# A change to a kernel

A Trainium2 kernel in Tile for eight cores. Each change is traced through the code before it is run; then its result is given, and at the end why.

## The inputs

From the reference program:

~~~python
D_MODEL = 1024
BATCH = 1
SEQ = 1024
DEPTH = 1
MEM_LEN = 256
HG_HEADS = 4
HG_DK = 128
HG_DV = 128
HG_WIDTH = HG_HEADS * HG_DV
HG_CHUNK = 64
SG_GROUPS = 4
SG_DIM = 128
SG_WIDTH = SG_GROUPS * SG_DIM
SG_CHUNK = 128
MIX_WIDTH = HG_WIDTH + SG_WIDTH
IN_WIDTH = 4 * HG_WIDTH + 2 * SG_WIDTH
X_HEADS = 4
X_HEAD_DIM = D_MODEL // X_HEADS
D_FF = 2816
ALPHA = (2.0 * DEPTH) ** 0.25
BETA = (8.0 * DEPTH) ** -0.25
LN_EPS = 1e-5
kernel_name = "hybrid_hgrn2_sgu_macaron_deepnorm"
_drawn_inputs = setup_float32
def setup_float32(seed: int = 0) -> dict:
    key = jax.random.key(0)
    ks = iter(jax.random.split(key, 48))
    L = DEPTH
    def nrm(shape, scale):
        return jax.random.normal(next(ks), shape, jnp.float32) * scale
    def gain(shape):
        return 1.0 + nrm(shape, 0.05)
    def bias(shape):
        return nrm(shape, 0.01)
    d_in = D_MODEL ** -0.5
    f_in = D_FF ** -0.5
    return {
        "x": nrm((BATCH, SEQ, D_MODEL), 1.0),
        "mem": nrm((BATCH, MEM_LEN, D_MODEL), 1.0),
        "ffn1_w_gate": nrm((L, D_MODEL, D_FF), d_in),
        "ffn1_w_up": nrm((L, D_MODEL, D_FF), d_in),
        "ffn1_w_down": nrm((L, D_FF, D_MODEL), f_in * BETA),
        "ln1_g": gain((L, D_MODEL)),
        "ln1_b": bias((L, D_MODEL)),
        "w_in": nrm((L, D_MODEL, IN_WIDTH), d_in),
        "hg_lb_logits": nrm((DEPTH + 1, HG_HEADS, HG_DK), 0.5),
        "hg_norm_g": gain((L, HG_DV)),
        "sg_ln_g": gain((L, SG_GROUPS, SG_DIM)),
        "sg_ln_b": bias((L, SG_GROUPS, SG_DIM)),
        "sg_w_s": nrm((L, SG_GROUPS, SG_CHUNK, SG_CHUNK), SG_CHUNK ** -0.5),
        "sg_b_s": gain((L, SG_GROUPS, SG_CHUNK)),
        "w_out": nrm((L, MIX_WIDTH, D_MODEL), (MIX_WIDTH ** -0.5) * BETA),
        "ln2_g": gain((L, D_MODEL)),
        "ln2_b": bias((L, D_MODEL)),
        "mem_ln_g": gain((L, D_MODEL)),
        "mem_ln_b": bias((L, D_MODEL)),
        "xa_w_q": nrm((L, D_MODEL, D_MODEL), d_in),
        "xa_w_k": nrm((L, D_MODEL, D_MODEL), d_in),
        "xa_w_v": nrm((L, D_MODEL, D_MODEL), d_in * BETA),
        "xa_w_o": nrm((L, D_MODEL, D_MODEL), d_in * BETA),
        "ln3_g": gain((L, D_MODEL)),
        "ln3_b": bias((L, D_MODEL)),
        "ffn2_w_gate": nrm((L, D_MODEL, D_FF), d_in),
        "ffn2_w_up": nrm((L, D_MODEL, D_FF), d_in),
        "ffn2_w_down": nrm((L, D_FF, D_MODEL), f_in * BETA),
        "ln4_g": gain((L, D_MODEL)),
        "ln4_b": bias((L, D_MODEL)),
    }
def setup_float32(seed=0):
    import zlib
    import numpy as np
    out = dict(_drawn_inputs(seed))
    spreads = {}
    factors = {'ln1_b': 4.805,
     'hg_norm_g': 5.016,
     'sg_ln_g': 7.085,
     'sg_ln_b': 30.206,
     'sg_b_s': 5.238,
     'ln2_b': 5.637,
     'mem_ln_g': 8.0,
     'mem_ln_b': 41.0,
     'ln3_b': 5.657,
     'ln4_b': 5.86}
    for name, (base, spread) in spreads.items():
        noise = np.random.default_rng([zlib.crc32(name.encode()), seed]).standard_normal(out[name].shape)
        drawn = base * np.exp(spread * noise) if base else spread * noise
        out[name] = __import__('jax').numpy.asarray(drawn.astype(out[name].dtype))
    for name, factor in factors.items():
        out[name] = (out[name] * factor).astype(out[name].dtype)
    return out
def setup_inputs():
    return {k: jnp.asarray(v).astype(jnp.bfloat16) for k, v in setup_float32(0).items()}
~~~

## The kernel

This version passes the check below. Parts that the changes do not touch are left out, as marked.

~~~python
import numpy as np
from concourse import bass, mybir
from concourse.libnrt import PhysicalAddress, get_dma_mask_from_physical, logical_to_physical_core_id
F32 = mybir.dt.float32
BF16 = mybir.dt.bfloat16
U16 = mybir.dt.uint16
AF = mybir.ActivationFunctionType
OP = mybir.AluOpType
# ... lines 9 to 14 stand in the diff
EPS_R = EPS / (ALPHA * ALPHA)
BIG = 1e34
def input_shard_spec():
    tok2 = ("core_a", "core_b")
    all8 = ("core_a", "core_b", "hbm")
    return {
        "x": (None, tok2, None),
        "ffn1_w_gate": (None, None, "hbm"),
        "ffn1_w_up": (None, None, "hbm"),
        "ffn1_w_down": (None, "hbm", None),
        "xa_w_k": (None, None, all8),
        "xa_w_v": (None, None, all8),
    }
def kernel(tc, ins, outs):
    nc = tc.nc
    V, A, T, G, S = nc.vector, nc.scalar, nc.tensor, nc.gpsimd, nc.sync
    out = outs[0]
    before = np.zeros((8 * P, 8), np.float32)
    for c in range(8):
        before[c * P:(c + 1) * P, :c] = 1.0
    before_t = nc.inline_tensor(before)
    from contextlib import ExitStack
    with ExitStack() as st:
        cst = st.enter_context(tc.tile_pool(name="cst", bufs=1))
        wp = st.enter_context(tc.tile_pool(name="wp", bufs=10))
        act = st.enter_context(tc.tile_pool(name="act", bufs=1))
        rot = st.enter_context(tc.tile_pool(name="rot", bufs=2))
        pmm = st.enter_context(tc.tile_pool(name="pmm", bufs=4, space=bass.MemoryType.PSUM))
        py = st.enter_context(tc.tile_pool(name="py", bufs=1, space=bass.MemoryType.PSUM))
        ptr = st.enter_context(tc.tile_pool(name="ptr", bufs=2, space=bass.MemoryType.PSUM))
        def mm_bank(shape, dt=F32):
            return pmm.tile(shape, dt, tag="mm", name="mm")
        def tr_bank(shape):
# ... lines 48 to 53 stand in the diff
        kv_all = act.tile([P, 8, 512], BF16, name="kv_all")
        be_mine = act.tile([P, 4], F32, name="be_mine")
        be_all = act.tile([P, 8, 4], F32, name="be_all")
        st_mine = act.tile([P, 512], BF16, name="st_mine")
        st_all = act.tile([P, 8, 512], BF16, name="st_all")
        o_mine = act.tile([P, D], BF16, name="o_mine")
        o_all = act.tile([P, 2, 7, 512], BF16, name="o_all")
        cc = st.enter_context(tc.collective(
            replica_groups=[list(range(8))],
            shared_outs=[part_recv[:], kv_all[:], be_all[:], st_all[:], o_all[:]], sems=6))
        s_part, s_kv, s_be, s_st, s_o0, s_o1 = cc.sems
        region = [None]
        def order(*engines):
            if region[0] is not None:
                region[0].__exit__(None, None, None)
            region[0] = tc.manual_schedule(engines=set(engines)) if engines else None
            if engines:
                region[0].__enter__()
        PE, ACT, DVE, POOL = (mybir.EngineType.PE, mybir.EngineType.Activation, mybir.EngineType.DVE,
                              mybir.EngineType.Pool)
        order(PE)
        xin = [act.tile([P, D], BF16, tag="tmp", bufs=8, name="xin") for _ in range(2)]
        for b in range(2):
            S.dma_start(out=xin[b][:], in_=ins["x"][0, b * P:(b + 1) * P, :])
        pid_a = A.partition_id()
        pid_v = V.partition_id()
        issued, depth = [], [3]
        def load(out, in_):
            d = S.dma_start(out=out, in_=in_)
            if len(issued) >= depth[0]:
                tc.add_manual_dep(d.ins, issued[-depth[0]].ins.name, mybir.DependencyInfo(
                    mybir.DependencyClass.Sync, mybir.DependencyReason.DATA), reason="pace")
            issued.append(d)
        def wtile():
            return wp.tile([P, 4096], BF16, tag="w", name="w")
        wg, wu, wd = ins["ffn1_w_gate"], ins["ffn1_w_up"], ins["ffn1_w_down"]
        f1_gu = []
        for p in range(6):
            n = 256 if p < 5 else 128
# ... lines 93 to 100 stand in the diff
            tv = t[:].rearrange("p (b n) -> p b n", b=4)
            for b0 in range(0, nb, 2):
                b1 = min(b0 + 2, nb)
                load(out=tv[:, b0:b1, :],
                     in_=w[r0 + b0 * P:r0 + b1 * P, :].rearrange("(b p) n -> p b n", p=P))
            return tv
        def load_cols(w, c0, n):
            t = wtile()
            tv = t[:].rearrange("p (k n) -> p k n", k=KB)
            for k0 in (0, 4):
                load(out=tv[:, k0:k0 + 4, 0:n],
                     in_=w[k0 * P:(k0 + 4) * P, c0:c0 + n].rearrange("(k p) n -> p k n", p=P))
            return tv
        f1_d = [load_rows(wd[0], b * P, min(4, 11 - b)) for b in (0, 4, 8)]
        memt = act.tile([P, 2, D], BF16, tag="m6", name="memt")
        load(out=memt[:], in_=ins["mem"][0].rearrange("(b p) d -> p b d", p=P))
        wkv = wtile()
        wkvv = wkv[:].rearrange("p (four k n) -> p four k n", four=4, k=KB)
        for j, nm in enumerate(("xa_w_k", "xa_w_v")):
            load(out=wkvv[:, j], in_=ins[nm][0].rearrange("(k p) n -> p k n", p=P))
        sgw = act.tile([P, 4, P], BF16, name="sgw")
        load(out=sgw[:], in_=ins["sg_w_s"][0].rearrange("g t s -> t g s"))
# ... lines 123 to 129 left out
        w_g = load_cols(w_in, 1536, 512)
        w_o = [load_rows(ins["w_out"][0], b * 512, 4) for b in range(2)]
        w_xq = [load_cols(ins["xa_w_q"][0], b * 512, 512) for b in range(2)]
        w_xo = [load_rows(ins["xa_w_o"][0], b * 512, 4) for b in range(2)]
        ln4 = cst.tile([P, 2, D], BF16, name="ln4")
        load(out=ln4[:, 0, :], in_=ins["ln4_g"][0:1, :].to_broadcast([P, D]))
        load(out=ln4[:, 1, :], in_=ins["ln4_b"][0:1, :].to_broadcast([P, D]))
# ... lines 137 to 143 left out
        ident = cst.tile([P, P], BF16, name="ident")
        G.memset(ident[:], 0.0)
        G.affine_select(out=ident[:], in_=ident[:], compare_op=OP.not_equal, fill=1.0, base=0,
                        pattern=[[-1, P]], channel_multiplier=1)
        tri = cst.tile([P, P], BF16, name="tri")
        G.memset(tri[:], 1.0)
        G.affine_select(out=tri[:], in_=tri[:], compare_op=OP.is_ge, fill=0.0, base=0,
                        pattern=[[1, P]], channel_multiplier=-1)
        ones_col = cst.tile([P, 1], BF16, name="ones_col")
        G.memset(ones_col[:], 1.0)
        ones_row = cst.tile([1, P], F32, name="ones_row")
        G.memset(ones_row[:], 1.0)
        mhalf = cst.tile([P, 4], F32, name="mhalf")
        G.memset(mhalf[:], -0.5)
        segm = cst.tile([P, 4, P], F32, name="segm")
        G.memset(segm[:], 1.0)
        G.memset(segm[:, :, 0:1], 0.0)
        rows = cst.tile([P, P], BF16, name="rows")
        G.memset(rows[:], 0.0)
        names = [("ln1_g", 8), ("ln1_b", 8), ("ln2_g", 8), ("ln2_b", 8), ("ln3_g", 8), ("ln3_b", 8),
                 ("mem_ln_g", 8), ("mem_ln_b", 8), ("hg_lb_logits", 8), ("sg_ln_g", 4), ("hg_norm_g", 1)]
        col = {}
        r = 0
        for nm, n in names:
            ap = ins[nm]
            if nm == "hg_lb_logits":
                src = ap.rearrange("a h d -> (a h) d")
            elif nm == "sg_ln_g":
                src = ap[0]
            elif nm == "hg_norm_g":
                src = ap[0:1, :]
            else:
                src = ap[0].rearrange("(k p) -> k p", p=P)
            G.dma_start(out=rows[r:r + n, :], in_=src)
            col[nm] = r
            r += n
        sgrow = cst.tile([1, 2, 512], BF16, name="sgrow")
        G.dma_start(out=sgrow[:, 0, :], in_=ins["sg_ln_b"][0].rearrange("g c -> (g c)").unsqueeze(0))
        G.dma_start(out=sgrow[:, 1, :], in_=ins["sg_b_s"][0].rearrange("g c -> (g c)").unsqueeze(0))
        pid_g = G.partition_id()
        bef = cst.tile([P, 8], F32, name="bef")
        G.dma_start(out=bef[:], in_=before_t[bass.ds(pid_g * P, P), :])
# ... lines 186 to 191 stand in the diff
                for k in range(4):
                    T.transpose(tp[:, k, :], xin[b][:, (hf * 4 + k) * P:(hf * 4 + k + 1) * P], ident[:])
                if hf == 0:
# ... lines 195 to 200 stand in the diff
            gp = mm_bank([P, 2, 256])
            up = mm_bank([P, 2, 256])
            for dst, j in ((gp, 0), (up, 1)):
                for b in range(nb):
                    for k in range(KB):
                        T.matmul(dst[:, b, :], lhsT=f1_gu[p][:, j, k, b * P:(b + 1) * P], rhs=xT[:, k, :],
                                 start=(k == 0), stop=(k == KB - 1))
            sg = rot.tile([P, 2, 256], F32, tag="sg", name="sg")
            A.activation(out=sg[:, 0:nb], in_=gp[:, 0:nb], func=AF.Silu)
            V.scalar_tensor_tensor(out=hT[:, 2 * p:2 * p + nb, :], in0=sg[:, 0:nb], scalar=0.5 / ALPHA,
                                   in1=up[:, 0:nb], op0=OP.mult, op1=OP.mult)
        prm = cst.tile([P, P], F32, name="prm")
        tp = tr_bank([P, 4, P])
        T.transpose(tp[:, 0, :], rows[:], ident[:])
        V.tensor_copy(out=prm[:], in_=tp[:, 0, :])
        def pc(nm, i):
            return prm[:, col[nm] + i:col[nm] + i + 1]
        def ffn1_down(dst, hf, c0, first, last):
            for b in range(11):
                T.matmul(dst[:], lhsT=hT[:, b, c0:c0 + P], rhs=f1_d[b // 4][:, b % 4, hf * 512:hf * 512 + 512],
                         start=(first and b == 0), stop=(last and b == 10), skip_group_check=True)
        for hf in range(2):
            yp = mm_bank([P, 512])
            ffn1_down(yp, hf, 0, True, True)
            if hf == 0:
                A.copy(out=part_mine[:, 0:512], in_=yp[:])
            else:
                V.tensor_copy(out=part_mine[:, 512:1024], in_=yp[:])
        for arm in tc.SwitchCoreId([mybir.EngineType.Pool], n=128):
            me = arm.pa.phys
            pa = PhysicalAddress.from_phys(me ^ 1)
            cc.remote_dma(part_recv[:], part_mine[:], remote_sem=s_part, pid=pa.pnc, routing_id=pa.rid,
                          dma_engine_mask=get_dma_mask_from_physical(me, me ^ 1))
        cc.wait_inc(s_part, 16, acquire=[part_recv[:]])
        def residual(dst, hf, src, c0):
            for k in range(4):
                kk = hf * 4 + k
                T.matmul(dst[:, k * P:(k + 1) * P], lhsT=src[:, kk, c0:c0 + P], rhs=ident[:],
                         start=(k == 0), stop=False, skip_group_check=True)
        y = ybank()
        for hf in range(2):
            residual(y[hf], hf, xT, P)
            ffn1_down(y[hf], hf, P, False, False)
# ... lines 244 to 266 stand in the diff
                    T.transpose(tp[:, k, :], n[:, kk * P:(kk + 1) * P], ident[:])
                for k in range(4):
                    kk = hf * 4 + k
                    if hf == 0:
                        A.activation(out=dst[:, kk, c0:c0 + P], in_=tp[:, k, :], func=AF.Identity,
                                     scale=pc(gn, kk), bias=pc(bn, kk))
# ... lines 273 to 312 stand in the diff
        V.tensor_tensor(out=lb[:, 1, :], in0=prm[:, lo + 4:lo + 8], in1=prm[:, lo:lo + 4], op=OP.subtract)
        A.activation(out=lb[:, 2, :], in_=lb[:, 1, :], func=AF.Exp)
        V.tensor_scalar(out=lb[:, 2, :], in0=lb[:, 2, :], scalar1=1.0, scalar2=None, op0=OP.add)
        V.reciprocal(out=lb[:, 0, :], in_=lb[:, 2, :])
        V.tensor_scalar(out=lb[:, 1, :], in0=lb[:, 0, :], scalar1=-1.0, scalar2=1.0, op0=OP.mult, op1=OP.add)
# ... lines 318 to 326 stand in the diff
            return ps
        def out_part(y, hf, w, src, kks, last):
            for kk in kks:
                T.matmul(y[hf][:], lhsT=src[:, kk, :], rhs=w[kk // 4][:, kk % 4, hf * 512:hf * 512 + 512],
                         start=False, stop=(last and kk == kks[-1]), skip_group_check=True)
        def proj_tok(w, src):
            ps = mm_bank([P, 512])
            for k in range(KB):
                T.matmul(ps[:], lhsT=src[:, k, :], rhs=w[:, k, :], start=(k == 0), stop=(k == KB - 1))
            return ps
        order(PE, ACT, DVE, POOL)
        sig = act.tile([P, 4, P], F32, tag="tmp", bufs=8, name="sig")
        lf = act.tile([P, 4, P], F32, tag="tmp", bufs=8, name="lf")
        kk_ = act.tile([P, 4, P], F32, name="kk_")
        bcs = act.tile([P, 4, P], F32, name="bcs")
        kt = act.tile([P, 4, 4, P], BF16, tag="m6", name="kt")
        sc = act.tile([P, 4, P], BF16, name="sc")
        iv = act.tile([P, 512], BF16, name="iv")
        dke = act.tile([P, 4, P], F32, tag="tmp", bufs=8, name="dke")
        kdT = act.tile([P, 4, P], BF16, name="kdT")
        bm_ = act.tile([P, 4, 4, 32], F32, tag="tmp", bufs=8, name="bm_")
        es = [act.tile([P, 4, P], F32, tag="ke", bufs=4, name="ke") for _ in range(4)]
        eb = act.tile([P, 4, P], F32, tag="tmp", bufs=8, name="eb")
        qh = act.tile([P, 4, P], BF16, name="qh")
        qt = act.tile([P, 4, P], BF16, name="qt")
        kd = act.tile([P, 4, P], BF16, name="kd")
        vg = act.tile([P, 4, P], F32, tag="tmp", bufs=8, name="vg")
        uT = act.tile([P, 4, P], F32, tag="tmp", bufs=8, name="uT")
# ... lines 355 to 362 stand in the diff
        for hh in range(2):
            hs = slice(2 * hh, 2 * hh + 2)
            for h in (2 * hh, 2 * hh + 1):
                V.tensor_scalar(out=lf[:, h, :], in0=sig[:, h, :], scalar1=lb[:, 1, h:h + 1], scalar2=lb[:, 0, h:h + 1],
                                op0=OP.mult, op1=OP.add)
            A.activation(out=lf[:, hs, :], in_=lf[:, hs, :], func=AF.Ln)
        for hh in range(2):
            hs = slice(2 * hh, 2 * hh + 2)
            V.tensor_tensor_scan(out=bcs[:, hs, :].rearrange("p h t -> p (h t)"),
                                 data0=segm[:, hs, :].rearrange("p h t -> p (h t)"),
                                 data1=lf[:, hs, :].rearrange("p h t -> p (h t)"), initial=0.0, op0=OP.mult, op1=OP.add)
        for h in range(4):
            G.tensor_scalar(out=kk_[:, h, :], in0=sig[:, h, :], scalar1=lb[:, 2, h:h + 1], scalar2=lb[:, 1, h:h + 1],
                            op0=OP.mult, op1=OP.add)
        V.tensor_copy(out=be_mine[:], in_=bcs[:, :, P - 1])
        inc = cc.remote_dma_broadcast_einops(be_all[:], be_mine[:], remote_sem=s_be, repeat="R p f -> S p R f")
        cc.wait_inc(s_be, inc, acquire=[be_all[:]])
        b4 = bcs[:].rearrange("p h (i t) -> p h i t", t=32)
        mid = bcs[:, :, 15:P:32]
        def ke_sub(E, i):
            n = 32 * (i + 1)
            E.tensor_tensor(out=es[i][:, :, 0:n], in0=bcs[:, :, 0:n], in1=mid[:, :, i:i + 1].to_broadcast([P, 4, n]),
                            op=OP.subtract)
        def ke_exp(i):
            n = 32 * (i + 1)
            A.activation(out=es[i][:, :, 0:n], in_=es[i][:, :, 0:n], func=AF.Exp, scale=-1.0)
        def ke_mul(i):
            n = 32 * (i + 1)
            V.scalar_tensor_tensor(out=kt[:, i, :, 0:n], in0=es[i][:, :, 0:n], scalar=BIG, in1=kk_[:, :, 0:n],
                                   op0=OP.min, op1=OP.mult)
        ke_sub(V, 3)
        ke_sub(V, 2)
        G.tensor_tensor(out=bm_[:], in0=b4, in1=mid.unsqueeze(3).to_broadcast([P, 4, 4, 32]), op=OP.subtract)
        ke_sub(G, 1)
        ke_sub(G, 0)
        for hh in range(2):
            hs = slice(2 * hh, 2 * hh + 2)
            for h in (2 * hh, 2 * hh + 1):
                A.activation(out=dke[:, h, :], in_=bcs[:, h, :], func=AF.Exp, scale=-1.0, bias=bcs[:, h, P - 1:P])
            V.tensor_tensor(out=kdT[:, hs, :], in0=dke[:, hs, :], in1=kk_[:, hs, :], op=OP.mult)
        tp = tr_bank([P, 4, P])
        for h in range(4):
            T.transpose(tp[:, h, :], kdT[:, h, :], ident[:])
        A.activation(out=bm_[:], in_=bm_[:], func=AF.Exp)
        A.copy(out=iv[:], in_=ivp[:])
        ke_exp(3)
        ke_exp(2)
        ke_exp(1)
        ke_exp(0)
        A.activation(out=eb[:], in_=bcs[:], func=AF.Exp)
        V.scalar_tensor_tensor(out=qt[:], in0=bm_[:].rearrange("p h i t -> p h (i t)"), scalar=BIG, in1=qp[:],
                               op0=OP.min, op1=OP.mult)
        V.tensor_copy(out=kd[:], in_=tp[:])
        ke_mul(3)
# ... lines 417 to 423 stand in the diff
        for h in range(4):
            T.matmul(upp[:, h, :], lhsT=kd[:, h, :], rhs=iv[:, h * P:(h + 1) * P], start=True, stop=True)
        A.copy(out=st_mine[:], in_=upp[:].rearrange("p h d -> p (h d)"))
        inc = cc.remote_dma_broadcast_einops(st_all[:], st_mine[:], remote_sem=s_st, repeat="R p f -> S p R f")
        cc.wait_inc(s_st, inc, acquire=[st_all[:]])
# ... lines 429 to 439 stand in the diff
            V.bn_stats(out=vst[:, g, :], in_=vg[:, g, :])
        for g in range(4):
            V.bn_aggr(out=vmv[:, g, :], in_=vst[:, g, :])
        vrs = act.tile([P, 4], F32, name="vrs")
# ... lines 444 to 456 stand in the diff
                            op0=OP.subtract, op1=OP.mult)
        gt = act.tile([P, 512], F32, tag="tmp", bufs=8, name="gt")
        A.activation(out=gt[:], in_=gp[:], func=AF.Tanh, scale=0.5)
        wgt = act.tile([P, 8, 4], F32, name="wgt")
# ... lines 461 to 468 stand in the diff
        op_ = mm_bank([P, 4, P])
        for h in range(4):
            T.matmul(op_[:, h, :], lhsT=sc[:, h, :], rhs=iv[:, h * P:(h + 1) * P], start=(h == 0), stop=False,
                     skip_group_check=True)
# ... lines 473 to 498 stand in the diff
        ss = act.tile([P, 4], F32, name="ss")
        for h in range(4):
            A.activation(out=sq[:, h, :], in_=op_[:, h, :], func=AF.Square, accum_out=ss[:, h:h + 1])
        rr = act.tile([P, 4], F32, name="rr")
        og = act.tile([P, 4, P], F32, tag="tmp", bufs=8, name="og")
        V.tensor_tensor(out=og[:], in0=op_[:], in1=gs_[:].rearrange("p (h d) -> p h d", h=4), op=OP.mult)
        V.tensor_scalar(out=rr[:], in0=ss[:], scalar1=1.0 / P, scalar2=EPS, op0=OP.mult, op1=OP.add)
        G.tensor_tensor(out=rr[:], in0=rr[:], in1=mhalf[:], op=OP.pow)
        oa = act.tile([P, 4, P], BF16, name="oa")
        for h in range(4):
            if h < 2:
                V.tensor_scalar(out=oa[:, h, :], in0=og[:, h, :], scalar1=rr[:, h:h + 1], scalar2=None, op0=OP.mult)
            else:
                A.activation(out=oa[:, h, :], in_=og[:, h, :], func=AF.Copy, scale=rr[:, h:h + 1])
        tp = tr_bank([P, 4, P])
        for h in range(4):
            T.transpose(tp[:, h, :], oa[:, h, :], ident[:])
        V.tensor_scalar(out=mixT[:, 0:4, :], in0=tp[:], scalar1=pc("hg_norm_g", 0), scalar2=0.5 / ALPHA,
                        op0=OP.mult, op1=OP.mult)
        for hf in range(2):
# ... lines 519 to 525 stand in the diff
        pr = act.tile([P, 4, 256], BF16, tag="tmp", bufs=8, name="pr")
# ... lines 527 to 591 stand in the diff
            g_, u_, d_, nb = f2[i]
            gp = mm_bank([P, 4, P])
# ... lines 594 to 602 stand in the diff
                                   in1=up[:, 0:nb], op0=OP.mult, op1=OP.mult)
        def down(i, hf):
            g_, u_, d_, nb = f2[i]
            for b in range(nb):
                T.matmul(y[hf][:], lhsT=h2f[:, 4 * i + b, :], rhs=d_[:, b, hf * 512:hf * 512 + 512],
                         start=False, stop=(i == 5 and b == nb - 1), skip_group_check=True)
        for i in range(6):
            gate_up(i)
            if i == 0:
                for hf in range(2):
                    residual(y[hf], hf, h3T, 0)
            elif i < 5:
                for hf in range(2):
                    down(i - 1, hf)
        for hf in range(2):
            down(4, hf)
            down(5, hf)
        stt = rot.tile([P, 2, 6], F32, tag="bst", name="bst")
        for hf in range(2):
            V.bn_stats(out=stt[:, hf, :], in_=y[hf][:])
        mv = rot.tile([P, 2], F32, tag="mv", name="mv")
        V.bn_aggr(out=mv[:], in_=stt[:].rearrange("p a b -> p (a b)"))
        rs = rot.tile([P, 2], F32, tag="rs", name="rs")
        V.tensor_scalar(out=mv[:, 1:2], in0=mv[:, 1:2], scalar1=EPS_R, scalar2=None, op0=OP.add)
        G.tensor_tensor(out=rs[:, 0:1], in0=mv[:, 1:2], in1=mhalf[:, 0:1], op=OP.pow)
        of = act.tile([P, D], F32, tag="x4", name="of")
        for hf in range(2):
            hs = slice(hf * 512, hf * 512 + 512)
            V.scalar_tensor_tensor(out=of[:, hs], in0=y[hf][:], scalar=mv[:, 0:1], in1=ln4[:, 0, hs],
                                   op0=OP.subtract, op1=OP.mult)
        for hf in range(2):
            hs = slice(hf * 512, hf * 512 + 512)
            V.scalar_tensor_tensor(out=o_mine[:, hs], in0=of[:, hs], scalar=rs[:, 0:1], in1=ln4[:, 1, hs],
                                   op0=OP.mult, op1=OP.add)
        for arm in tc.SwitchCoreId([mybir.EngineType.Pool], n=512):
            me, rank = arm.pa.phys, arm.logical % 8
            dst = logical_to_physical_core_id(arm.logical - rank, arm.node_id_4)
            if rank == 0:
                srcs = [logical_to_physical_core_id(arm.logical + r, arm.node_id_4) for r in range(1, 8)]
                total = sum(bin(get_dma_mask_from_physical(p, me)).count("1") for p in srcs)
                for hf, sem in ((0, s_o0), (1, s_o1)):
                    cc.wait_inc(sem, total, acquire=[o_all[:, hf]])
            else:
                pa = PhysicalAddress.from_phys(dst)
                for hf, sem in ((0, s_o0), (1, s_o1)):
                    cc.remote_dma(o_all[:, hf, rank - 1, :], o_mine[:, hf * 512:hf * 512 + 512], remote_sem=sem,
                                  pid=pa.pnc, routing_id=pa.rid,
                                  dma_engine_mask=get_dma_mask_from_physical(me, dst))
        pid_s = S.partition_id()
        with tc.If(pid_s == 0):
            S.dma_start(out=out[0, 0:P, :], in_=o_mine[:])
            for hf in range(2):
                S.dma_start(out=out[0, P:, hf * 512:hf * 512 + 512].rearrange("(r p) f -> p r f", r=7),
                            in_=o_all[:, hf])
        order()
~~~

## The check

Each version is built for the chip and then run in the instruction-level simulator with its race detector on. The run must end, and the outputs must be finite and agree with the reference within bounds. A version can fail by a data race, a semaphore race, a deadlock, NaN or inf, wrong values, a read of memory that it has not written, or a refusal by the build. The simulator fills memory that was never written with NaN and refuses most reads of bytes that still belong to an earlier tile. Tile gives a tile its slot at its first write; tiles of one tag take their slots in the order in which the code first writes them, while other ready work may be reordered; a deadlock over slots is found when the kernel is built.

## Change 1, to the kernel above

~~~diff
--- before.py
+++ after.py
@@ -9,6 +9,7 @@
 AX = mybir.AxisListType
 P = 128
 KB = 8
+KORD = (4, 5, 6, 7, 0, 1, 2, 3)
 D = 1024
 ALPHA = 2.0 ** 0.25
 EPS = 1e-5
@@ -48,6 +49,12 @@
             return ptr.tile(shape, BF16, tag="tr", name="tr")
         def ybank():
             return [py.tile([P, 512], F32, tag=f"y{h}", name=f"y{h}") for h in range(2)]
+        fz = cst.tile([P, 512], BF16, name="fz")
+        V.memset(fz[:], 0.0)
+        def fill(n):
+            ps = mm_bank([P, 512])
+            for _ in range(n):
+                T.matmul(ps[:], lhsT=fz[:, 0:P], rhs=fz[:], start=True, stop=True)
         part_mine = act.tile([P, D], BF16, name="part_mine")
         part_recv = act.tile([P, D], BF16, name="part_recv")
         kv_mine = act.tile([P, 512], BF16, name="kv_mine")
@@ -93,8 +100,9 @@
             t = wtile()
             tv = t[:].rearrange("p (two k n) -> p two k n", two=2, k=KB)
             for j, w in enumerate((wg, wu)):
-                load(out=tv[:, j, :, 0:n],
-                     in_=w[0, :, p * 256:p * 256 + n].rearrange("(k p) n -> p k n", p=P))
+                for k0, k1 in (((0, 4), (4, 8)) if p == 0 else ((0, 8),)):
+                    load(out=tv[:, j, k0:k1, 0:n],
+                         in_=w[0, k0 * P:k1 * P, p * 256:p * 256 + n].rearrange("(k p) n -> p k n", p=P))
             f1_gu.append(tv)
         def load_rows(w, r0, nb):
             t = wtile()
@@ -186,6 +194,7 @@
         xT = act.tile([P, KB, 256], BF16, tag="x4", name="xT")
         off_a = (pid_a % 2, 1 - pid_a % 2)
         off_v = (pid_v % 2, 1 - pid_v % 2)
+        fill(6)
         for b in range(2):
             for hf in range(2):
                 tp = tr_bank([P, 4, P])
@@ -195,6 +204,7 @@
                     V.tensor_copy(out=xT[:, 0:4, bass.ds(off_v[1 - b] * P, P)], in_=tp[:])
                 else:
                     A.copy(out=xT[:, 4:8, bass.ds(off_a[1 - b] * P, P)], in_=tp[:])
+            fill(2)
         hT = act.tile([P, 11, 256], BF16, tag="h7", name="hT")
         for p in range(6):
             nb = 2 if p < 5 else 1
@@ -244,23 +254,25 @@
         def ln_stats(y, eps):
             stt = rot.tile([P, 2, 6], F32, tag="bst", name="bst")
             for hf in range(2):
-                V.bn_stats(out=stt[:, hf, :], in_=y[hf][:])
+                V.bn_stats(out=stt[:, hf, :], in_=y[hf][:] if not isinstance(y[hf], bass.AP) else y[hf])
             mv = rot.tile([P, 2], F32, tag="mv", name="mv")
             V.bn_aggr(out=mv[:], in_=stt[:].rearrange("p a b -> p (a b)"))
             rs = rot.tile([P, 2], F32, tag="rs", name="rs")
             V.tensor_scalar(out=mv[:, 1:2], in0=mv[:, 1:2], scalar1=eps, scalar2=None, op0=OP.add)
             G.tensor_tensor(out=rs[:, 0:1], in0=mv[:, 1:2], in1=mhalf[:, 0:1], op=OP.pow)
-            V.tensor_scalar(out=rs[:, 1:2], in0=mv[:, 0:1], scalar1=rs[:, 0:1], scalar2=-1.0,
+            G.tensor_scalar(out=rs[:, 1:2], in0=mv[:, 0:1], scalar1=rs[:, 0:1], scalar2=-1.0,
                             op0=OP.mult, op1=OP.mult)
-            return rs
-        def ln_T(y, eps, gn, bn, dst, c0=0):
-            rs = ln_stats(y, eps)
+            return mv, rs
+        def ln_T(y, eps, gn, bn, dst, c0=0, wait_fill=0):
+            y0, y1 = [t if isinstance(t, bass.AP) else t[:] for t in y]
+            mv, rs = ln_stats(y, eps)
             n = rot.tile([P, D], BF16, tag="nrm", name="nrm")
-            A.activation(out=n[:, 0:512], in_=y[0][:] if not isinstance(y[0], bass.AP) else y[0],
-                         func=AF.Identity, scale=rs[:, 0:1], bias=rs[:, 1:2])
-            V.tensor_scalar(out=n[:, 512:1024], in0=y[1][:] if not isinstance(y[1], bass.AP) else y[1],
-                            scalar1=rs[:, 0:1], scalar2=rs[:, 1:2], op0=OP.mult, op1=OP.add)
-            for hf in range(2):
+            V.tensor_scalar(out=n[:, 512:1024], in0=y1, scalar1=mv[:, 0:1], scalar2=rs[:, 0:1],
+                            op0=OP.subtract, op1=OP.mult)
+            A.activation(out=n[:, 0:512], in_=y0, func=AF.Identity, scale=rs[:, 0:1], bias=rs[:, 1:2])
+            if wait_fill:
+                fill(wait_fill)
+            for hf in (1, 0):
                 tp = tr_bank([P, 4, P])
                 for k in range(4):
                     kk = hf * 4 + k
@@ -273,40 +285,20 @@
                     else:
                         V.tensor_scalar(out=dst[:, kk, c0:c0 + P], in0=tp[:, k, :], scalar1=pc(gn, kk),
                                         scalar2=pc(bn, kk), op0=OP.mult, op1=OP.add)
+        h1T = act.tile([P, KB, P], BF16, tag="hres", bufs=2, name="h1T")
         mT = act.tile([P, KB, 256], BF16, name="mT")
-        for mb in range(2):
+        for mb in (0,):
             ln_T([memt[:, mb, 0:512], memt[:, mb, 512:1024]], EPS, "mem_ln_g", "mem_ln_b", mT, mb * P)
+        for hf in range(2):
+            T.matmul(y[hf][:], lhsT=ident[:], rhs=part_recv[:, hf * 512:hf * 512 + 512], start=False, stop=True,
+                     skip_group_check=True)
+        ln_T([memt[:, 1, 0:512], memt[:, 1, 512:1024]], EPS, "mem_ln_g", "mem_ln_b", mT, P)
         wT = act.tile([P, 4, P], BF16, name="wT")
         tp = tr_bank([P, 4, P])
         for g in range(4):
             T.transpose(tp[:, g, :], sgw[:, g, :], ident[:])
         V.tensor_tensor(out=wT[:], in0=tp[:], in1=tri[:].unsqueeze(1).to_broadcast([P, 4, P]), op=OP.mult)
-        rp = mm_bank([P, 512])
-        T.matmul(rp[0:1, :], lhsT=ones_col[:], rhs=wT[:].rearrange("p g t -> p (g t)"), start=True, stop=True)
-        srow = act.tile([1, 3, 512], F32, tag="m6", name="srow")
-        V.tensor_copy(out=srow[:, 0, :], in_=rp[0:1, :])
-        V.tensor_copy(out=srow[:, 1:3, :], in_=sgrow[:])
-        kvp = mm_bank([P, 512])
-        for k in range(KB):
-            T.matmul(kvp[:, 0:256], lhsT=wkvv[:, 0, k, :], rhs=mT[:, k, :], start=(k == 0), stop=(k == KB - 1))
-        for mb in range(2):
-            for k in range(KB):
-                T.matmul(kvp[:, 256 + mb * P:256 + (mb + 1) * P], lhsT=mT[:, k, mb * P:(mb + 1) * P],
-                         rhs=wkvv[:, 1, k, :], start=(k == 0), stop=(k == KB - 1))
-        A.copy(out=kv_mine[:], in_=kvp[:])
-        inc = cc.remote_dma_broadcast_einops(kv_all[:], kv_mine[:], remote_sem=s_kv, repeat="R p f -> S p R f")
-        cc.wait_inc(s_kv, inc, acquire=[kv_all[:]])
-        bp = mm_bank([P, 4, P])
-        for g in range(4):
-            gs = slice(g * P, (g + 1) * P)
-            T.matmul(bp[:, g, :], lhsT=srow[:, 1, gs], rhs=srow[:, 0, gs], start=True, stop=False)
-            T.matmul(bp[:, g, :], lhsT=ones_row[:], rhs=srow[:, 2, gs], start=False, stop=True)
-        sgb = act.tile([P, 4, P], F32, name="sgb")
-        V.tensor_copy(out=sgb[:], in_=bp[:])
-        for hf in range(2):
-            T.matmul(y[hf][:], lhsT=ident[:], rhs=part_recv[:, hf * 512:hf * 512 + 512], start=False, stop=True,
-                     skip_group_check=True)
-        h1T = act.tile([P, KB, P], BF16, tag="hres", bufs=2, name="h1T")
+        fill(2)
         ln_T(y, EPS_R, "ln1_g", "ln1_b", h1T)
         lb = cst.tile([P, 3, 4], F32, name="lb")
         lo = col["hg_lb_logits"]
@@ -318,9 +310,9 @@
         V.tensor_scalar(out=lb[:, 2, :], in0=lb[:, 1, :], scalar1=-1.0, scalar2=None, op0=OP.mult)
         def proj_T_h(ps, w, src, heads):
             for h in heads:
-                for k in range(KB):
+                for k in KORD:
                     T.matmul(ps[:, h, :], lhsT=w[:, k, h * P:(h + 1) * P], rhs=src[:, k, :],
-                             start=(k == 0), stop=(k == KB - 1))
+                             start=(k == KORD[0]), stop=(k == KORD[-1]))
         def proj_T(w, src):
             ps = mm_bank([P, 4, P])
             proj_T_h(ps, w, src, range(4))
@@ -355,8 +347,23 @@
         G.memset(kt[:], 0.0)
         G.memset(sc[:], 0.0)
         fp = proj_T(w_f, h1T)
+        rp = mm_bank([P, 512])
+        T.matmul(rp[0:1, :], lhsT=ones_col[:], rhs=wT[:].rearrange("p g t -> p (g t)"), start=True, stop=True)
+        srow = act.tile([1, 3, 512], F32, tag="h7", name="srow")
+        V.tensor_copy(out=srow[:, 0, :], in_=rp[0:1, :])
+        V.tensor_copy(out=srow[:, 1:3, :], in_=sgrow[:])
         ivp = proj_tok(w_iv, h1T)
         qp = proj_T(w_q, h1T)
+        bp = mm_bank([P, 4, P])
+        for g in range(4):
+            gs = slice(g * P, (g + 1) * P)
+            T.matmul(bp[:, g, :], lhsT=srow[:, 1, gs], rhs=srow[:, 0, gs], start=True, stop=False)
+            T.matmul(bp[:, g, :], lhsT=ones_row[:], rhs=srow[:, 2, gs], start=False, stop=True)
+        sgb = act.tile([P, 4, P], F32, name="sgb")
+        V.tensor_scalar(out=sgb[:], in0=bp[:], scalar1=1.0 / ALPHA, scalar2=None, op0=OP.mult)
+        sgl = act.tile([P, 4], F32, name="sgl")
+        V.tensor_scalar(out=sgl[:], in0=prm[:, col["sg_ln_g"]:col["sg_ln_g"] + 4], scalar1=1.0 / ALPHA, scalar2=None,
+                        op0=OP.mult)
         vp = proj_tok(w_v, h1T)
         A.activation(out=sig[:], in_=fp[:], func=AF.Tanh, scale=0.5)
         V.tensor_scalar(out=sig[:], in0=sig[:], scalar1=0.5, scalar2=0.5, op0=OP.mult, op1=OP.add)
@@ -417,7 +424,6 @@
         ke_mul(2)
         ke_mul(1)
         ke_mul(0)
-        V.tensor_tensor(out=qh[:], in0=eb[:], in1=qp[:], op=OP.mult)
         uu = mm_bank([P, 4, P])
         proj_T_h(uu, w_u, h1T, (0, 1))
         upp = mm_bank([P, 4, P])
@@ -429,11 +435,19 @@
         proj_T_h(uu, w_u, h1T, (2, 3))
         A.activation(out=vg[:], in_=vp[:].rearrange("p (g c) -> p g c", g=4), func=AF.Gelu_apprx_tanh)
         A.activation(out=uT[:], in_=uu[:], func=AF.Gelu_apprx_tanh)
+        V.tensor_tensor(out=qh[:], in0=eb[:], in1=qp[:], op=OP.mult)
+        gp = proj_tok(w_g, h1T)
         scp = mm_bank([P, 4, P])
         for h in range(4):
             for i in range(4):
                 T.matmul(scp[:, h, 32 * i:32 * i + 32], lhsT=kt[:, i, h, :], rhs=qt[:, h, 32 * i:32 * i + 32],
                          start=True, stop=True)
+        bmk = act.tile([P, 8, 4], F32, name="bmk")
+        sfx = act.tile([P, 8, 4], F32, name="sfx")
+        G.tensor_tensor(out=bmk[:], in0=be_all[:], in1=bef[:].unsqueeze(2).to_broadcast([P, 8, 4]), op=OP.mult)
+        G.tensor_copy(out=sfx[:, 6, :], in_=bmk[:, 7, :])
+        for c in range(5, -1, -1):
+            G.tensor_tensor(out=sfx[:, c, :], in0=sfx[:, c + 1, :], in1=bmk[:, c + 1, :], op=OP.add)
         vst = act.tile([P, 4, 6], F32, name="vst")
         vmv = act.tile([P, 4, 2], F32, name="vmv")
         for g in range(4):
@@ -444,13 +458,11 @@
         V.tensor_scalar(out=vrs[:], in0=vmv[:, :, 1], scalar1=EPS, scalar2=None, op0=OP.add)
         G.tensor_tensor(out=vrs[:], in0=vrs[:], in1=mhalf[:], op=OP.pow)
         V.copy_predicated(out=sc[:], mask=tri[:].bitcast(U16).unsqueeze(1).to_broadcast([P, 4, P]), data=scp[:])
-        gp = proj_tok(w_g, h1T)
-        bmk = act.tile([P, 8, 4], F32, name="bmk")
-        sfx = act.tile([P, 8, 4], F32, name="sfx")
-        V.tensor_tensor(out=bmk[:], in0=be_all[:], in1=bef[:].unsqueeze(2).to_broadcast([P, 8, 4]), op=OP.mult)
-        V.tensor_copy(out=sfx[:, 6, :], in_=bmk[:, 7, :])
-        for c in range(5, -1, -1):
-            V.tensor_tensor(out=sfx[:, c, :], in0=sfx[:, c + 1, :], in1=bmk[:, c + 1, :], op=OP.add)
+        ub = act.tile([P, 4, P], F32, tag="tmp", bufs=8, name="ub")
+        G.tensor_tensor(out=ub[:], in0=uT[:], in1=sgb[:], op=OP.mult)
+        ug = act.tile([P, 4, P], F32, tag="tmp", bufs=8, name="ug")
+        for g in range(4):
+            A.activation(out=ug[:, g, :], in_=uT[:, g, :], func=AF.Copy, scale=sgl[:, g:g + 1])
         vn = act.tile([P, 4, P], BF16, name="vn")
         for g in range(4):
             V.tensor_scalar(out=vn[:, g, :], in0=vg[:, g, :], scalar1=vmv[:, g, 0:1], scalar2=vrs[:, g:g + 1],
@@ -461,8 +473,16 @@
         A.activation(out=wgt[:, 0:7, :], in_=sfx[:, 0:7, :], func=AF.Exp)
         V.tensor_tensor(out=wgt[:, 0:7, :], in0=wgt[:, 0:7, :], in1=bef[:, 0:7].unsqueeze(2).to_broadcast([P, 7, 4]),
                         op=OP.mult)
-        gs_ = act.tile([P, 512], F32, tag="tmp", bufs=8, name="gs_")
-        V.scalar_tensor_tensor(out=gs_[:], in0=gt[:], scalar=1.0, in1=gp[:], op0=OP.add, op1=OP.mult)
+        kvp = mm_bank([P, 512])
+        for k in range(KB):
+            T.matmul(kvp[:, 0:256], lhsT=wkvv[:, 0, k, :], rhs=mT[:, k, :], start=(k == 0), stop=(k == KB - 1))
+        for mb in range(2):
+            for k in range(KB):
+                T.matmul(kvp[:, 256 + mb * P:256 + (mb + 1) * P], lhsT=mT[:, k, mb * P:(mb + 1) * P],
+                         rhs=wkvv[:, 1, k, :], start=(k == 0), stop=(k == KB - 1))
+        A.copy(out=kv_mine[:], in_=kvp[:])
+        inc = cc.remote_dma_broadcast_einops(kv_all[:], kv_mine[:], remote_sem=s_kv, repeat="R p f -> S p R f")
+        cc.wait_inc(s_kv, inc, acquire=[kv_all[:]])
         sp = mm_bank([P, 4, P])
         for g in range(4):
             T.matmul(sp[:, g, :], lhsT=vn[:, g, :], rhs=wT[:, g, :], start=True, stop=True)
@@ -473,26 +493,28 @@
         y = ybank()
         for hf in range(2):
             residual(y[hf], hf, h1T, 0)
-        ob = act.tile([P, 4, P], F32, tag="tmp", bufs=8, name="ob")
-        for g in range(4):
-            V.scalar_tensor_tensor(out=ob[:, g, :], in0=sp[:, g, :], scalar=pc("sg_ln_g", g), in1=sgb[:, g, :],
-                                   op0=OP.mult, op1=OP.add)
         mixT = act.tile([P, 8, P], BF16, name="mixT")
-        V.scalar_tensor_tensor(out=mixT[:, 4:8, :], in0=ob[:], scalar=1.0 / ALPHA, in1=uT[:], op0=OP.mult, op1=OP.mult)
+        V.tensor_tensor(out=ug[:], in0=sp[:], in1=ug[:], op=OP.mult)
+        V.tensor_tensor(out=mixT[:, 4:8, :], in0=ug[:], in1=ub[:], op=OP.add)
         us = act.tile([P, 7, 4, P], BF16, tag="h7", name="us")
+        n_us = 0
         for c in range(7):
             for h in range(4):
                 src = st_all[:, c, h * P:(h + 1) * P]
-                if h == 3 and c in (1, 3, 5, 6):
+                e = "AVGAVAGVAAVAGVAVGAVAGVAVAVAV"[n_us]
+                n_us += 1
+                if e == "G":
                     G.tensor_scalar(out=us[:, c, h, :], in0=src, scalar1=wgt[:, c, h:h + 1], scalar2=None, op0=OP.mult)
-                elif h >= 2:
-                    A.activation(out=us[:, c, h, :], in_=src, func=AF.Identity, scale=wgt[:, c, h:h + 1])
+                elif e == "A":
+                    A.activation(out=us[:, c, h, :], in_=src, func=AF.Copy, scale=wgt[:, c, h:h + 1])
                 else:
                     V.tensor_scalar(out=us[:, c, h, :], in0=src, scalar1=wgt[:, c, h:h + 1], scalar2=None, op0=OP.mult)
         for c in range(7):
             for h in range(4):
                 T.matmul(op_[:, h, :], lhsT=qh[:, h, :], rhs=us[:, c, h, :], start=False, stop=(c == 6),
                          skip_group_check=True)
+        gs_ = act.tile([P, 512], F32, tag="tmp", bufs=8, name="gs_")
+        V.scalar_tensor_tensor(out=gs_[:], in0=gt[:], scalar=1.0, in1=gp[:], op0=OP.add, op1=OP.mult)
         for hf in range(2):
             out_part(y, hf, w_o, mixT, (4, 5, 6, 7), False)
         sq = act.tile([P, 4, P], F32, tag="tmp", bufs=8, name="sq")
@@ -519,7 +541,8 @@
             out_part(y, hf, w_o, mixT, (0, 1, 2, 3), True)
         order(PE)
         h2T = act.tile([P, KB, P], BF16, tag="hres", bufs=2, name="h2T")
-        ln_T(y, EPS_R, "ln2_g", "ln2_b", h2T)
+        ln_T(y, EPS_R, "ln2_g", "ln2_b", h2T, wait_fill=9)
+        order(PE, ACT, DVE)
         qT = act.tile([P, 8, P], BF16, tag="tmp", bufs=8, name="qT")
         mx = act.tile([P, 4], F32, name="mx")
         sm = act.tile([P, 4], F32, name="sm")
@@ -527,65 +550,71 @@
         pn = act.tile([P, 4, 256], BF16, tag="tmp", bufs=8, name="pn")
         pT = act.tile([P, 4, 2, P], BF16, tag="tmp", bufs=8, name="pT")
         oT = act.tile([P, 8, P], BF16, tag="tmp", bufs=8, name="oT")
-        def q_blocks(ps, b, js):
-            for j in js:
-                for k in range(KB):
-                    T.matmul(ps[:, j, :], lhsT=w_xq[b][:, k, j * P:(j + 1) * P], rhs=h2T[:, k, :],
-                             start=(k == 0), stop=(k == KB - 1))
-        def scores(b):
-            ps = mm_bank([P, 2, 256])
-            for j in range(2):
-                h = 2 * b + j
-                for e in range(2):
-                    T.matmul(ps[:, j, :], lhsT=qT[:, 2 * h + e, :], rhs=kv_all[:, 2 * h + e, 0:256],
-                             start=(e == 0), stop=(e == 1))
-            V.tensor_reduce(out=mx[:, 2 * b:2 * b + 2], in_=ps[:], axis=AX.X, op=OP.max, negate=True)
-            for j in range(2):
-                h = 2 * b + j
-                A.activation(out=pr[:, h, :], in_=ps[:, j, :], func=AF.Exp, bias=mx[:, h:h + 1],
-                             accum_out=sm[:, h:h + 1])
-            V.tensor_scalar(out=sm[:, 2 * b:2 * b + 2], in0=sm[:, 2 * b:2 * b + 2], scalar1=ALPHA, scalar2=None,
-                            op0=OP.mult)
-            V.reciprocal(out=sm[:, 2 * b:2 * b + 2], in_=sm[:, 2 * b:2 * b + 2])
-            for j in range(2):
-                h = 2 * b + j
-                V.tensor_scalar(out=pn[:, h, :], in0=pr[:, h, :], scalar1=sm[:, h:h + 1], scalar2=None, op0=OP.mult)
-        def p_trans(b):
-            tp = tr_bank([P, 4, P])
-            for j in range(4):
-                h, mb = 2 * b + j // 2, j % 2
-                T.transpose(tp[:, j, :], pn[:, h, mb * P:(mb + 1) * P], ident[:])
-            V.tensor_copy(out=pT[:, 2 * b:2 * b + 2].rearrange("p h m t -> p (h m) t"), in_=tp[:])
-        def pv(b):
-            ps = mm_bank([P, 4, P])
-            for j in range(4):
-                sl, h = 4 * b + j, (4 * b + j) // 2
+        qps = {}
+        def q_head(h):
+            if h % 2 == 0:
+                qps[h // 2] = mm_bank([P, 4, P])
+            ps, j = qps[h // 2], 2 * (h % 2)
+            proj_T_h(ps, w_xq[h // 2], h2T, (j, j + 1))
+            A.activation(out=qT[:, 2 * h:2 * h + 2, :], in_=ps[:, j:j + 2, :], func=AF.Copy, scale=1.0 / 16)
+        def score(h):
+            ps = mm_bank([P, 256])
+            for e in range(2):
+                T.matmul(ps[:], lhsT=qT[:, 2 * h + e, :], rhs=kv_all[:, 2 * h + e, 0:256], start=(e == 0), stop=(e == 1))
+            V.tensor_reduce(out=mx[:, h:h + 1], in_=ps[:], axis=AX.X, op=OP.max, negate=True)
+            return ps
+        def soft(h, ps):
+            A.activation(out=pr[:, h, :], in_=ps[:], func=AF.Exp, bias=mx[:, h:h + 1], accum_out=sm[:, h:h + 1])
+        def norm(h):
+            V.reciprocal(out=sm[:, h:h + 1], in_=sm[:, h:h + 1])
+            V.tensor_scalar(out=pn[:, h, :], in0=pr[:, h, :], scalar1=sm[:, h:h + 1], scalar2=1.0 / ALPHA,
+                            op0=OP.mult, op1=OP.mult)
+        def p_trans(h):
+            tp = tr_bank([P, 2, P])
+            for mb in range(2):
+                T.transpose(tp[:, mb, :], pn[:, h, mb * P:(mb + 1) * P], ident[:])
+            V.tensor_copy(out=pT[:, h], in_=tp[:])
+        def pv(h):
+            ps = mm_bank([P, 2, P])
+            for e in range(2):
                 for mb in range(2):
-                    T.matmul(ps[:, j, :], lhsT=kv_all[:, sl, 256 + mb * P:256 + (mb + 1) * P], rhs=pT[:, h, mb, :],
-                             start=(mb == 0), stop=(mb == 1))
-            A.copy(out=oT[:, 4 * b:4 * b + 4, :], in_=ps[:])
-        ps0 = mm_bank([P, 4, P])
-        q_blocks(ps0, 0, range(4))
-        A.activation(out=qT[:, 0:4, :], in_=ps0[:], func=AF.Copy, scale=1.0 / 16)
-        ps1 = mm_bank([P, 4, P])
-        q_blocks(ps1, 1, (0, 1))
-        scores(0)
-        q_blocks(ps1, 1, (2, 3))
-        A.activation(out=qT[:, 4:8, :], in_=ps1[:], func=AF.Copy, scale=1.0 / 16)
+                    T.matmul(ps[:, e, :], lhsT=kv_all[:, 2 * h + e, 256 + mb * P:256 + (mb + 1) * P],
+                             rhs=pT[:, h, mb, :], start=(mb == 0), stop=(mb == 1))
+            A.copy(out=oT[:, 2 * h:2 * h + 2, :], in_=ps[:])
+        q_head(0)
+        q_head(1)
+        s0 = score(0)
+        soft(0, s0)
+        q_head(2)
+        s1 = score(1)
+        norm(0)
+        soft(1, s1)
+        q_head(3)
+        p_trans(0)
+        s2 = score(2)
+        norm(1)
+        soft(2, s2)
+        p_trans(1)
         y = ybank()
         for hf in range(2):
             residual(y[hf], hf, h2T, 0)
-        scores(1)
-        p_trans(0)
+        s3 = score(3)
+        norm(2)
+        soft(3, s3)
         pv(0)
+        pv(1)
+        p_trans(2)
+        norm(3)
         out_part(y, 0, w_xo, oT, (0, 1, 2, 3), False)
-        p_trans(1)
+        p_trans(3)
+        pv(2)
         out_part(y, 1, w_xo, oT, (0, 1, 2, 3), False)
-        pv(1)
+        pv(3)
         for hf in range(2):
             out_part(y, hf, w_xo, oT, (4, 5, 6, 7), True)
+        order(PE)
         h3T = act.tile([P, KB, P], BF16, tag="hres", bufs=2, name="h3T")
-        ln_T(y, EPS_R, "ln3_g", "ln3_b", h3T)
+        ln_T(y, EPS_R, "ln3_g", "ln3_b", h3T, wait_fill=9)
         y = ybank()
         h2f = act.tile([P, 22, P], BF16, tag="h7", name="h2f")
         def gate_up(i):
@@ -594,9 +623,9 @@
             up = mm_bank([P, 4, P])
             for dst, w in ((gp, g_), (up, u_)):
                 for b in range(nb):
-                    for k in range(KB):
+                    for k in KORD:
                         T.matmul(dst[:, b, :], lhsT=w[:, k, b * P:(b + 1) * P], rhs=h3T[:, k, :],
-                                 start=(k == 0), stop=(k == KB - 1))
+                                 start=(k == KORD[0]), stop=(k == KORD[-1]))
             sg = rot.tile([P, 4, P], F32, tag="sg", name="sg")
             A.activation(out=sg[:, 0:nb], in_=gp[:, 0:nb], func=AF.Silu)
             V.scalar_tensor_tensor(out=h2f[:, 4 * i:4 * i + nb, :], in0=sg[:, 0:nb], scalar=0.5 / ALPHA,
~~~

### Trace

1. The hunks in order.
- Header: adds `KORD`, a permutation of 0..7.
- `fz` [P,512] BF16 in `cst`, and `fill(n)`, which takes one `mm` bank per call.
- `f1_gu`: the p=0 loads become four instead of two.
- `fill(6)` and `fill(2)` join the `xT` loop.
- `ln_stats`/`ln_T`: also returns `mv`, moves `rs[:,1:2]` to G, uses subtract/mult on V, runs the halves as (1,0), and adds `wait_fill`.
- Memory LN and `part_recv`: the matmuls into `y` move between the two LNs; `rp`, `kvp`, `bp` and the s_kv exchange leave.
- `proj_T_h`: `KORD`.
- Mixer: `rp`, `srow` (tag m6 to h7), `bp`, `sgb` (prescaled) and `sgl` arrive; `qh`, `gp`, `bmk`, `sfx`, `kvp`, s_kv and `gs_` move; `ob` becomes `ub`/`ug`; `us` gets an engine string.
- Attention: per-head functions, under `order(PE, ACT, DVE)`.
- `gate_up`: `KORD`.

2. `fill`: who writes its operands, and does its bank harm anyone? `V.memset(fz[:], 0.0)` covers all 512 columns before the first `fill(6)`. Each matmul is [128x128] by [128x512] into 2 KiB, one bank, with `start=True, stop=True`. The Trainium skill's PSUM page says such a start clears bits only in its own bank and quadrants. `ps` is its own tile, so open sums in `y0`/`y1` are untouched. Nobody reads `ps`; its release follows its last PE write. PSUM stays at 4 + 2 + 2 = 8 banks.

3. The p=0 loads: k0,k1 = (0,4) and (4,8) for j=0 and 1 cover all eight k blocks. Source rows 0:512 and 512:1024 match destination shape [P,4,256]. Pacing edges point only backward in `issued`, so no cycle forms there.

4. `ln_T` arithmetic: V computes (y1 - mean)*rs, ACT computes rs*y0 + (-mean*rs); both are the same normalisation. The G instruction reads `mv` and `rs`, both SBUF F32, and never PSUM. `mv[:,0:1]` comes from `bn_aggr`, and `rs[:,0:1]` from G's `pow`, before their readers. Could G read its own earlier output stale? Both are per-partition, in the same core's partitions, and Tile adds the dependency. The order (1,0) changes no index: `kk = hf * 4 + k` still selects the parameter. Memory inputs are APs, taken by `isinstance`.

5. `part_recv` matmuls: they follow `residual`, whose k=0 start clears the bank, and `ffn1_down` with no start. They add with `start=False`, as needed. The PE stops there until `acquire=[part_recv[:]]`. The partner's send comes before its own wait and reads `part_mine`, copied from earlier PE work. No cross-core cycle arises.

6. Tag changes. m6 now holds `memt` (2*1024*2 = 4096 B) then `kt` (4*4*128*2 = 4096 B); `G.memset(kt[:], 0.0)` waits for memory-LN reads already in the code. h7 runs `hT`, `srow`, `us`, `h2f`: 5632, 6144, 7168, 5632 B, so the slot keeps its maximum. `srow` waits for `ffn1_down` on `hT`, earlier on PE. `us` waits for the `bp` matmuls, also earlier. m6 loses 2048 B against 1024 B for `fz` and a small `sgl`, so space does not grow.

7. `mm` slots through the mixer, four in all. `fp`, `rp`, `ivp`, `qp` fill them. `bp` can take the slot of `rp`, released by `V.tensor_copy(out=srow[:, 0, :]...`, earlier on DVE. `vp` can take that of `bp` after `sgb`, or that of `fp` after `sig`. By `uu`, `fp` and `bp` are released. By `upp`, `A.copy(out=iv[:]...` has released `ivp`, so the holders are `qp`, `vp`, `uu`, `upp`: exactly four.

8. Does delaying `qh` deadlock `gp`? `gp` comes after `A.copy(out=st_mine...` (frees `upp`), the `vg` and `uT` activations, and `qh` itself (frees `qp`). None of these needs `gp`. `scp` then has free slots; `copy_predicated` frees it. The next holders are `gp`, `kvp`, `sp`, `op_`: four, with `kvp` freed by the `kv_mine` copy and `gp` by `gs_`, which waits on `gt` and needs nothing later. No slot cycle.

9. Engine cycles in the fully ordered region. DVE blocks at `srow` on `rp`, then at `sgb` on `bp`; PE's `bp` waits only for `srow`. ACT's `wgt` exponential waits for Pool's `sfx`, which waits for s_be and sits behind the s_st wait. Each core sends `be_mine` and `st_mine` before waiting, and neither send needs `sfx`. DVE's `vn` needs Pool's `pow`, which needs DVE's `vrs` add, earlier in its own order. These close.

10. The moved s_kv exchange: `mT` is complete from both LNs, and `wkvv` must still be resident. `wp` has ten slots: 6 + 3 + `wkv`. Holding `wkv` longer leaves nine slots recycled by FFN1. Lines 123-129 are left out; with the five projections used (`w_f, w_iv, w_q, w_v, w_u`), then `w_g` and two `w_o`, eight tiles are wanted before or after `kvp`, and nine fit. `w_xq` onwards is wanted only after `kvp`, so even waiting for `wkv` itself is safe. `kvp` group starts follow finished groups in the bank; starts clear bits, not data. s_kv keeps its own semaphore, with send before wait. The first read of `kv_all` is `score(0)`, after the acquire.

11. Gating algebra: formerly (sp*g + b)*u/ALPHA. Now `ub` = u*(b/ALPHA), `ug` = u*(g/ALPHA), then sp*ug + ub: equal. `sgl` is a per-partition column per group. G's `ub` reads `uT` and `sgb`, both SBUF, so the rule against GpSimd in PSUM is met; V reads `sp` as its only PSUM input.

12. `tmp` has eight slots of 2048 B. At `ub`: `sig`, `lf`, `bm_`, `dke` and `eb` have all had their last readers (`kk_`, scan, `qt`, `kdT`, `qh`). Live are `vg`, `uT`, `ub`, `ug`, `gt`; `gs_`, `sq` and `og` come later, after `vn` and `mixT` free some. No stall.

13. `us` string: AVGA VAGV AAVA GVAV GAVA GVAV AVAV is 28 characters, one per (c,h); the last index is 27. `sfx` slots 6, then 5..0, are written before `wgt` reads 0:7. G reads `st_all` and `wgt`, both SBUF.

14. Attention. `q_head(0)` writes columns 0,1 and `q_head(1)` 2,3 of one bank while ACT reads the first pair. The PSUM page warns that PE write against ACT read in one bank collides; both are accesses of one tile, and Tile serialises same-bank pairs on two engines. Starts leave the other pair's data. Each `norm(h)` precedes `p_trans(h)`: 0, 1, 2, 3 all checked, and each `pv(h)` follows its `p_trans`. `out_part(..., (0,1,2,3))` comes after pv(0), pv(1); blocks 4..7 after pv(2), pv(3). The scale sm^-1/ALPHA matches the former 1/(sm*ALPHA).

15. Attention slots: at `score(2)` at most `qps[1]`, `s1`, `s2` and one spare are held; `soft` frees each score and copy 3 frees `qps[1]`. ACT's order copy0, copy1, exp0, copy2, exp1, copy3, exp2, exp3, then the `pv` copies never waits on something behind it. `tmp` needs five slots here.

16. `KORD` in `proj_T_h` and `gate_up`: start at k=4, stop at k=3, all eight blocks summed; groups within a bank run one after another. Sum order changes only rounding.

17. Weighing: no fault found. The riskiest new access is late `qh` holding `qp` through `upp`; it closes because `A.copy(out=iv[:], in_=ivp[:])` frees the fourth slot first and `st_mine` frees one for `gp`. The remaining doubt is in the left-out load lines. The forecast is a pass.

Verdict before the run: it passes the check (chance of passing: 88 in 100).

### Result

The version passed the check.

## Why change 1 passed

A near version deadlocked:

~~~text
concourse.bass_interp.DeadlockException: Deadlock detected!
Tile srow_914 (needed by I-915, InstTensorCopy from kernel.py::353) is waiting for a slot of tag 'm6' of pool 'act' (bufs=1); all of that tag's slots are held by kt_861.
Tile w_216 (needed by I-217, InstDMACopy from kernel.py::89) is waiting for a slot of tag 'w' (without tag= or offset=, a tile's tag is its name) of pool 'wp' (bufs=10); all of that tag's slots are held by w_172, w_186, w_189, w_192, w_195, w_198, w_201, w_204, w_207, w_210.
If the tiles on a line above must be live at the same time, raise bufs= for their tag or give some of them another tag.
[cut]
~~~

From that version to this one:

~~~diff
--- before.py
+++ after.py
@@ -350,5 +350,5 @@
         rp = mm_bank([P, 512])
         T.matmul(rp[0:1, :], lhsT=ones_col[:], rhs=wT[:].rearrange("p g t -> p (g t)"), start=True, stop=True)
-        srow = act.tile([1, 3, 512], F32, tag="m6", name="srow")
+        srow = act.tile([1, 3, 512], F32, tag="h7", name="srow")
         V.tensor_copy(out=srow[:, 0, :], in_=rp[0:1, :])
         V.tensor_copy(out=srow[:, 1:3, :], in_=sgrow[:])
~~~

The place that could most easily have broken is the slot of `srow`, which now gets its first write after that of `kt`. The code runs `G.memset(kt[:], 0.0)` before `V.tensor_copy(out=srow[:, 0, :], in_=rp[0:1, :])`. With `tag="m6"` and one slot, `srow` would need `kt` to be released. The last readers of `kt` are the `scp` matmuls, which need `ke_mul`; that is a DVE write placed after the `srow` copy, in a region where `order(PE, ACT, DVE, POOL)` fixes the DVE order. The copy would wait for work queued behind itself.

The near version shows exactly this: `srow_914` waits for tag `m6`, "all of that tag's slots are held by kt_861". Its second line, `w_216` without a `wp` slot, went away with the same repair, which changes nothing but the tag of `srow`.

What keeps it right is `tag="h7"`. The previous holder there is `hT`, whose last readers, the `ffn1_down` matmuls, stand earlier in PE order. The next holder, `us`, needs only the `bp` matmuls to have finished, and those also come earlier. Before the change, `srow` was first written before `kt`, so `m6` was safe for it.

The rule, from the check's text and the message: tiles of one tag take slots in code order of first write, and in a tag with one slot a tile waits for its predecessor's release.

On a chip. No chip run of this version is shown, and a pass in the simulator leaves that open.

The trace in hindsight. The forecast was right. Step 6 decided it: `srow` waits for `hT` and `us` for the `bp` matmuls, both earlier on PE. It did not trace the `m6` cycle, and step 17 ranked late `qh` as riskier.

Step 9 is false where Pool's `sfx` "sits behind the s_st wait": by default `cc.wait_inc` executes nothing and holds no engine; accesses to `st_all` wait for that count, and `sfx` makes none.

Step 10 rested on left-out load lines; the pass settles, for the build and simulator, that the `wp` order does not deadlock.

To carry over. When a block that writes a single-slot tagged tile moves past another tile's first write, redo that tag's order and check that the earlier tile's last reader does not wait on work behind the moved write on an ordered engine.
